# A change to a kernel

A Trainium2 kernel in raw Bass. Each change is traced through the code before it is run; then its result is given, and at the end why.

## The inputs

From the reference program:

~~~python
D_MODEL = 1024
BATCH = 1
SEQ = 1024
DEPTH = 1
DEC_BATCH = 8
DEC_SEQ = 8
PAST_LEN = 8192
PAGE_SIZE = 128
RET_HEADS = 8
RET_DK = 64
RET_DV = D_MODEL // RET_HEADS
RET_CHUNK = 128
ROPE_BASE = 10000.0
LRU_WIDTH = D_MODEL
LRU_BLOCKS = 16
LRU_BW = LRU_WIDTH // LRU_BLOCKS
CONV_W = 4
LRU_C = 8.0
PEER_HEADS = 8
PEER_NKEYS = 128
PEER_N = PEER_NKEYS * PEER_NKEYS
PEER_DKEY = 256
PEER_HALF = PEER_DKEY // 2
PEER_TOPK = 16
PEER_BLOCK = 128
Q_W = RET_HEADS * RET_DK
V_W = RET_HEADS * RET_DV
IN_WIDTH = 2 * Q_W + 2 * V_W + 2 * LRU_WIDTH + 2 * D_MODEL
EPS = 1e-6
kernel_name = "hybrid_retention_rglru_peer_adaln_step"
F32 = jnp.float32
_drawn_inputs = setup_inputs
def setup_inputs(seed: int = 0) -> dict:
    key = jax.random.key(seed)
    ks = jax.random.split(key, 32)
    nrm = lambda k, shape, s: jax.random.normal(k, shape, F32) * s
    gain = lambda k, shape: 1.0 + 0.05 * jax.random.normal(k, shape, F32)
    a0 = jax.random.uniform(ks[17], (DEPTH, LRU_WIDTH), F32, minval=0.9, maxval=0.999)
    return {
        "x_prompt": nrm(ks[0], (BATCH, SEQ, D_MODEL), 1.0),
        "x_sample": nrm(ks[1], (DEC_BATCH, DEC_SEQ, D_MODEL), 1.0),
        "c_prompt": nrm(ks[2], (BATCH, D_MODEL), 1.0),
        "c_sample": nrm(ks[3], (DEC_BATCH, D_MODEL), 1.0),
        "state_ret": nrm(ks[4], (DEPTH, DEC_BATCH, RET_HEADS, RET_DK, RET_DV), 0.5),
        "state_lru": nrm(ks[5], (DEPTH, DEC_BATCH, LRU_WIDTH), 0.5),
        "state_conv": nrm(ks[6], (DEPTH, DEC_BATCH, CONV_W - 1, LRU_WIDTH), 1.0),
        "w_ada": nrm(ks[7], (DEPTH, D_MODEL, 6 * D_MODEL), 0.5 * D_MODEL ** -0.5),
        "b_ada": nrm(ks[8], (DEPTH, 6 * D_MODEL), 0.01),
        "norm1_w": gain(ks[9], (DEPTH, D_MODEL)),
        "w_in": nrm(ks[10], (DEPTH, D_MODEL, IN_WIDTH), D_MODEL ** -0.5),
        "ret_gn_w": gain(ks[11], (DEPTH, V_W)),
        "conv_w": nrm(ks[12], (DEPTH, CONV_W, LRU_WIDTH), CONV_W ** -0.5),
        "conv_b": nrm(ks[13], (DEPTH, LRU_WIDTH), 0.01),
        "lru_wa": nrm(ks[14], (DEPTH, LRU_BLOCKS, LRU_BW, LRU_BW), LRU_BW ** -0.5),
        "lru_ba": nrm(ks[15], (DEPTH, LRU_WIDTH), 0.01),
        "lru_wx": nrm(ks[16], (DEPTH, LRU_BLOCKS, LRU_BW, LRU_BW), LRU_BW ** -0.5),
        "lru_bx": nrm(ks[18], (DEPTH, LRU_WIDTH), 0.01),
        "lru_lambda": jnp.log(a0) - jnp.log1p(-a0),
        "w_out": nrm(ks[19], (DEPTH, D_MODEL, D_MODEL), D_MODEL ** -0.5),
        "norm2_w": gain(ks[20], (DEPTH, D_MODEL)),
        "peer_wq": nrm(ks[21], (DEPTH, D_MODEL, PEER_HEADS * PEER_DKEY), D_MODEL ** -0.5),
        "peer_k1": nrm(ks[22], (DEPTH, PEER_NKEYS, PEER_HALF), PEER_HALF ** -0.5),
        "peer_k2": nrm(ks[23], (DEPTH, PEER_NKEYS, PEER_HALF), PEER_HALF ** -0.5),
        "peer_u": nrm(ks[24], (DEPTH, PEER_N, D_MODEL), D_MODEL ** -0.5),
        "peer_v": nrm(ks[25], (DEPTH, PEER_N, D_MODEL), 1.0),
        "final_norm_w": gain(ks[26], (D_MODEL,)),
    }
def setup_inputs(seed=0):
    import zlib
    import numpy as np
    out = dict(_drawn_inputs(seed))
    spreads = {}
    factors = {'ret_gn_w': 3.738, 'lru_ba': 24.815, 'lru_bx': 8.0}
    for name, (base, spread) in spreads.items():
        noise = np.random.default_rng([zlib.crc32(name.encode()), seed]).standard_normal(out[name].shape)
        drawn = base * np.exp(spread * noise) if base else spread * noise
        out[name] = __import__('jax').numpy.asarray(drawn.astype(out[name].dtype))
    for name, factor in factors.items():
        out[name] = (out[name] * factor).astype(out[name].dtype)
    return out
~~~

## The kernel

This version passes the check below. Parts that the changes do not touch are left out, as marked.

~~~python
import math
from contextlib import ExitStack
import numpy as np
import concourse.bass as bass
from concourse import mybir
F32 = mybir.dt.float32
U32 = mybir.dt.uint32
BF16 = mybir.dt.bfloat16
ALU = mybir.AluOpType
ACT = mybir.ActivationFunctionType
AX = mybir.AxisListType.X
P = 128
D = 1024
KC = D // P
SEQ = 1024
# ... lines 16 to 20 left out
H = 8
# ... lines 22 to 29 left out
NKEY = 128
# ... lines 31 to 33 left out
BANK = 512
STAIRS = ((0, 1, 16, 0), (1, 1, 8, 16), (2, 2, 5, 24), (4, 4, 3, 34), (8, 8, 1, 46))
NCAND = 54
ADA_W = 512
ADA_CH = ADA_W // P
NSLAB = 6 * D // ADA_W
EARLY = (2, 3, 0, 1)
# ... lines 41 to 44 left out
GT = 2 * P
NGRP = SEQ // GT
SG = 0
XG = ((0, GT + TS), (GT + TS, GT), (2 * GT + TS, GT), (3 * GT + TS, GT))
PW = 2 * NKEY
HK = NKEY // 2
VB, SB, VD = 4, 4, 6
QB = P // SB
EB = 4
NSU = H // 2
NUNIT = NGRP * H + NSU
# ... lines 56 to 58 left out
TKU = 17
NU = SEQ + TS
FIRST_Q, LAST_Q = -2, 4 * NGRP - 3
SLOTS = 14
ORDER = (0, 1, 8, 2, 3, 4, 5, 6, 7)
def stages():
# ... lines 65 to 69 left out
    for n, i in enumerate(range(FIRST_Q, LAST_Q + 1)):
        rows.append((i, cuts[n], cuts[n + 1], units[n], units[n + 1], QB))
    return rows
def steps(row):
    _, n0, n1, m0, m1, count = row
    pieces = (m1 - m0) * NPIECE
    for j in range(count):
        yield (range(m0 * NPIECE + pieces * j // count, m0 * NPIECE + pieces * (j + 1) // count),
               range(n0 + (n1 - n0) * j // count, n0 + (n1 - n0) * (j + 1) // count))
def placed():
    done, read = [], []
    for row in stages():
        for pieces, cols in steps(row):
            for x in pieces:
                if x % NPIECE == NPIECE - 1:
                    done.append(cols.start)
                if x % NPIECE == 9:
                    read.append(cols.start)
    return done, read
def tables():
# ... lines 90 to 112 left out
    c = {
# ... lines 114 to 118 left out
        "ident": np.eye(P),
# ... lines 120 to 127 left out
        self.nt = self.n // P
# ... lines 129 to 138 left out
class Chain:
    def __init__(self, eng, sem):
        self.eng, self.sem, self.base, self.k, self.off = eng, sem, 0, 0, None
    def __call__(self, ins):
        self.k += 1
        ins.then_inc(self.sem, 1)
        at = self.base + self.k
        self.eng.wait_ge(self.sem, at if self.off is None else self.off + at)
# ... lines 147 to 154 left out
def program(nc, I, O, S):
    ctx = ExitStack()
    def sem(name):
        return ctx.enter_context(nc.semaphore(name))
    def sb(c, name, shape, dt=F32):
        return c.enter_context(nc.sbuf_tensor(name, shape, dt))
    def bc(ap, axis, shape):
        return ap.unsqueeze(axis).broadcast_to(shape)
    def pslice(z, bank, n):
        return bank[:, n * BANK:n * BANK + z.slices[n][1] - z.slices[n][0]]
    def evac(z, out, bank, func, **kw):
        if z.sample:
            return nc.scalar.activation(out, bank[:, 0:TA], func, **kw)
        two = bank[:, :].rearrange("p (n c) -> p n c", c=BANK)[:, :, 0:CUT]
# ... lines 169 to 172 left out
    with ctx:
        vacc = ctx.enter_context(nc.psum_tensor("vacc", [P, KC, GT], F32))
        scat = [ctx.enter_context(nc.psum_tensor(f"scat{i}", [P, 512], F32)) for i in range(2)]
        tps = ctx.enter_context(nc.psum_tensor("tps", [P, 512], F32))
        nps = ctx.enter_context(nc.psum_tensor("nps", [P, 512], F32))
        vflat = vacc[:, :, :].rearrange("p k t -> p (k t)")
        pj, pk, R = vflat[:, 0:2 * BANK], vflat[:, 2 * BANK:4 * BANK], scat
        dve_chain, act_chain, pool_chain = sem("dve_chain"), sem("act_chain"), sem("pool_chain")
        dl_ = Chain(nc.vector, dve_chain)
# ... lines 182 to 201 left out
        ident = sb(ctx, "ident", [P, P])
# ... lines 203 to 209 left out
        scr = sb(ctx, "scr", [P, 2, 2 * PW])
# ... lines 211 to 218 left out
        oh2 = sb(ctx, "oh2", [P, 2, SB, NKEY], BF16)
        oh1 = sb(ctx, "oh1", [P, EB, SB // 2, HK, 2], BF16)
        oh1w = sb(ctx, "oh1w", [P, 2, 3, SB // 2, HK, 2], BF16)
        e1s, e2s = sb(ctx, "e1s", [P, GT], BF16), sb(ctx, "e2s", [P, GT])
        wpart = sb(ctx, "wpart", [P, GT // SB, 3, SB // 2, 2], BF16)
# ... lines 224 to 232 left out
        scr_, cand_, cid_ = (t[:, :, :].rearrange("p a b -> p (a b)") for t in (scr, cand, cid))
# ... lines 234 to 254 left out
        lruo = carve(e2s, 0, [P, KC, 1 + NB])
# ... lines 256 to 267 left out
        def w_in_load(sp, f, j):
            a, b = (0, CW) if j == 0 else (CW + (j - 1) * P, CW + j * P)
            dst = w_qkv if j == 0 else w_part[j - 1]
            src = I["w_in"][bass.ds(f, 1), :, a:b].rearrange("o (k p) n -> p (o k) n", p=P)
            sp.dma_start(dst[:, :, :], src).then_inc(w_in_sems[j], 16)
        def wab_load(sp, f):
            for q in range(2):
                src = I["wax"][bass.ds(f, 1), 64 * q:64 * q + 64].rearrange("o p a e -> p (o a) e")
                sp.dma_start(wab[64 * q:64 * q + 64, :, 64 * q:64 * q + 64], src).then_inc(wab_in, 16)
        def s0_load(sp, f):
            src = I["state_ret"][:, bass.ds(f, 1)].rearrange("b o k v -> k (b o) v")
            sp.dma_start(S0[:, :, :], src).then_inc(S0_in, 16)
        def slab_load(sp, f):
            src = I["w_ada"][:, bass.ds(f * ADA_W + len(EARLY) * ADA_W, ADA_W)].rearrange("(k p) n -> p k n", p=P)
            sp.dma_start(ada_late[:, :, :], src).then_inc(ada_in[0], 16)
# ... lines 283 to 295 left out
        with nc.Block() as block:
            @block.sync
            def _(sp):
# ... lines 299 to 301 left out
                for dst, src in ((cT, "cT"), (vec, "vec"), (bada, "bada"), (ident, "ident")):
                    sp.dma_start(dst[:], I[src]).then_inc(small_in, 16)
# ... lines 304 to 315 left out
                for dst, src in ((rope_c, "rope_c"), (rope_s, "rope_s"), (dmask, "dmask"), (smask, "smask"), (xi, "xi"),
                                 (zeta, "zeta"), (szeta, "szeta"), (gch, "gch"), (h0, "h0"), (c0, "c0"), (iota, "iota")):
                    sp.dma_start(dst[:], I[src]).then_inc(small_in, 16)
# ... lines 319 to 322 left out
            def _(act):
# ... lines 324 to 335 left out
                def copy_row(i):
# ... lines 337 to 340 left out
                    act.activation(row[u], R[u][0:1 + NB, 0:ADA_W], ACT.Copy).then_inc(row_ready, 1)
# ... lines 342 to 349 left out
                act.activation(rstdB[:, 0:CUT], nps[:, 0:CUT], ACT.Sqrt, bias=epsb[:, 0:1], scale=1.0 / D).then_inc(sd_ready, 1)
                act.activation(rstdB[:, CUT:LATER], tps[:, 0:CUT], ACT.Sqrt, bias=epsb[:, 0:1], scale=1.0 / D).then_inc(sd_ready, 1)
# ... lines 352 to 358 left out
            def _(pe):
                pe.wait_ge(ones_ready, 4)
                pe.wait_ge(act_done, 1)
                def sums(z, lo):
                    for k in range(KC):
                        pe.wait_ge(sq_ready, lo + k + 1)
                        for n, (a, b) in enumerate(z.slices):
                            dst = pslice(z, pj, n) if z.sample else (nps, tps)[n][:, 0:CUT]
# ... lines 367 to 378 left out
                def turn(i):
                    u = i % 2
                    pe.wait_ge(row_ready, i + 1)
                    if i >= 2:
                        pe.wait_ge(mod_read, i - 1)
                    hold(pe)
                    for m in range(ADA_CH):
                        mm = pe.transpose(pk[:, u * 512 + m * 9:u * 512 + (m + 1) * 9], row[u][:, m * P:(m + 1) * P], ident[0:1 + NB, 0:1 + NB])
                    mm.then_inc(row_turned, 1)
# ... lines 388 to 390 left out
                turn(0)
                turn(1)
# ... lines 393 to 395 left out
                turn(2)
                turn(3)
# ... lines 398 to 486 left out
        def mg_load(sp, g, heads):
            n = XG[g][1]
            src = S["mga"] if g == 0 else S["mgb"][:, :, (g - 1) * GT:g * GT]
            sp.dma_start(hn2T[g][:, 0:heads, 0:n], src[0:heads].rearrange("f p t -> p f t")).then_inc(mg_in[g % 2], 16)
# ... lines 491 to 502 left out
        def mixed_high(pe, z, g):
# ... lines 504 to 507 left out
            if g == SG:
                pe.wait_ge(var_free, z.base + H + 1)
                for m in range(KC):
                    for k in range(KC):
                        src = hn2T[g][:, k, GT:] if k < KC - 1 else z.osb[:, GT:]
                        mm = pe.matmul(scat[0][:, m * TS:(m + 1) * TS], wo[:, k, m * P:(m + 1) * P], src, start=(k == 0), stop=(k == KC - 1))
# ... lines 514 to 563 left out
        def tokens_high(act, z, f):
# ... lines 565 to 567 left out
            act.activation(z.tok[:, lo:hi, :], pk[:, 0:(hi - lo) * CW].rearrange("p (t c) -> p t c", c=CW), ACT.Copy).then_inc(pk_free, 1)
        def tokens_low(act, z, f):
# ... lines 570 to 572 left out
            act.activation(z.tok[:, lo:hi, :], pj[:, 0:(hi - lo) * CW].rearrange("p (t c) -> p t c", c=CW), ACT.Copy).then_inc(qkv_ready, 1)
            act.wait_ge(qkv_ready, f + (b + 1))
            act.sem_inc(pj_free, 1)
        def mix_scalar(act, z, f, last):
# ... lines 577 to 579 left out
            if z.sample:
                act.activation(z.xr[:, HIST:HIST + FIRST], pj[:, 0:FIRST], ACT.Copy)
                act.activation(z.xrs[:, :, 0:HIST], c0[:, fs, :].rearrange("p o (b j) -> p (o b) j", j=HIST), ACT.Copy)
                act.activation(z.xrs[:, :, HIST:], seqs(pj[:, FIRST:TA], NS), ACT.Copy).then_inc(xr_ready, 1)
            else:
                act.activation(z.xr[:, 0:HIST], convo[:, fs, 0:HIST].rearrange("p o j -> p (o j)"), ACT.Copy)
                evac(z, z.xr[:, HIST:], pj, ACT.Copy).then_inc(xr_ready, 1)
# ... lines 587 to 628 left out
            for n, (lo, hi) in enumerate(z.slices):
# ... lines 630 to 633 left out
        def qkv_tiles(pe, z, bank, tiles, free, ready):
            pe.wait_ge(*free)
            for t in range(*tiles):
                dst = bank[:, (t - tiles[0]) * CW:(t - tiles[0] + 1) * CW]
# ... lines 638 to 647 left out
        def mix_tensor(pe, z, f, last):
            b = z.base
            use = {"pj": 1, "pk": 1}
            def bank_wait(bank):
                n = 5 if bank == "pj" else 4
                pe.wait_ge(pj_free if bank == "pj" else pk_free, f * n + (n * b + use[bank] + 1))
                use[bank] += 1
            def part(j, bank, s):
                if s >= len(z.slices):
                    return
                if s == 0:
                    pe.wait_ge(w_in_sems[j], f * 16 + (16 * b + 16))
                    bank_wait(bank)
                lo, hi = z.slices[s]
                for k in range(KC):
                    mm = pe.matmul(pslice(z, pj if bank == "pj" else pk, s), w_part[j - 1][:, k, :], z.hnT[:, k, lo:hi], start=(k == 0), stop=(k == KC - 1))
                if s == len(z.slices) - 1:
                    ready, n = (pj_ready, 5) if bank == "pj" else (pk_ready, 4)
                    mm.then_inc(ready, 1)
                    pe.wait_ge(ready, f * n + (n * b + use[bank]))
                    pe.sem_inc(w_used[j], 1)
            def lru_gate(g):
                bank_wait("pj")
                for n, (lo, hi) in enumerate(z.slices):
# ... lines 672 to 682 left out
            def transposes(which, quad):
# ... lines 684 to 687 left out
                for n, (w, t) in enumerate([(which, t) for t in range(*quad)] if which < 2 else [(0, z.nt), (1, z.nt)]):
                    mm = pe.transpose(r[0:DK, n * P:(n + 1) * P], z.qkr[:, t, w, :], ident[:, :])
                mm.then_inc(st_ready, 1)
            def kv(quad):
                r = stage_wait()
                pe.wait_ge(kz_ready, f + (b + 1))
                for n, c in enumerate(range(*quad)):
                    mm = pe.matmul(r[0:DK, n * P:(n + 1) * P], z.kz[:, c, :], z.tok[:, c, P:2 * P], start=True, stop=True)
                mm.then_inc(st_ready, 1)
            def score(quad):
                r = stage_wait()
                pe.wait_ge(qkT_ready, f + (b + 1))
                for n, c in enumerate(range(*quad)):
# ... lines 701 to 721 left out
            def slab_turn():
# ... lines 723 to 725 left out
                for m in range(ADA_CH):
                    mm = pe.transpose(r[:, m * 9:(m + 1) * 9], z.row[:, m * P:(m + 1) * P], ident[0:1 + NB, 0:1 + NB])
                mm.then_inc(st_ready, 1)
            def outp(quad):
                r = stage_wait()
                pe.wait_ge(pT_ready, f + (b + 1))
                for n, c in enumerate(range(*quad)):
# ... lines 733 to 744 left out
            def mean(s, src, wait):
# ... lines 746 to 748 left out
                mm = pe.matmul(r[:, 0:hi - lo], onesm[:, :], src[:, lo:hi], start=True, stop=True)
# ... lines 750 to 806 left out
        def mix_vector(v, z, f, fill):
# ... lines 808 to 935 left out
            for i, (lo, hi) in enumerate(z.slices):
# ... lines 937 to 1026 left out
        sc0 = vbuf[:, :, :].rearrange("p s (h n) -> p (s h) n", n=2 * PW)
        scst = [carve(sqb_, u * 2 * PW, [P, 2 * PW]) for u in range(2)]
# ... lines 1029 to 1031 left out
        done, read = placed()
        wq_in = [sem(f"wq_in{i}") for i in range(4)]
        hn_out, sp_out, sc_in = [sem(f"hn_out{i}") for i in range(2)], [sem(f"sp_out{i}") for i in range(2)], [sem(f"sc_in{i}") for i in range(2)]
        x2_out = sem("x2_out")
        x2_ready, sq_ready2, ssum2, sd2, hn2_ready = (sem(n) for n in ("x2_ready", "sq_ready2", "ssum2", "sd2", "hn2_ready"))
        scaled2, q_ps, qh_ready, s_ps, s_ready, tr_ready, tr_free = (sem(n) for n in ("scaled2", "q_ps", "qh_ready", "s_ps", "s_ready", "tr_ready", "tr_free"))
        tk, dk, pos_ready, hot_ready, idx_ready, max_ready, exp_ready = (sem(n) for n in ("tk", "dk", "pos_ready", "hot_ready", "idx_ready", "max_ready", "exp_ready"))
        landed = [sem(f"landed{i}") for i in range(VD)]
        h_in, v_in = [sem("h_in0"), sem("h_in1")], [sem(f"v_in{i}") for i in range(VB)]
        used, v_used, gelu_ready, tr4_ready, picks_ready, oh_ready, sc_ps, w_evac, vacc_ready, ev_ready = (sem("s4_" + n) for n in (
            "used", "v_used", "gelu_ready", "tr4_ready", "picks_ready", "oh_ready", "sc_ps", "w_evac", "vacc_ready", "ev_ready"))
        x2g_in, sq4_ready, sums_ready, rs_ready, y_ready, y_out, ef_ready, acc_ready, oh2_ready, abs_ready, eq_ready = (sem("s4_" + n) for n in (
            "x2g_in", "sq4_ready", "sums_ready", "rs_ready", "y_ready", "y_out", "ef_ready", "acc_ready", "oh2_ready", "abs_ready", "eq_ready"))
        xs_in, trs_ready, xs_ready, sqs_ready, ns_ready, rss_ready, ys_ready = (sem("s4_" + n) for n in (
            "xs_in", "trs_ready", "xs_ready", "sqs_ready", "ns_ready", "rss_ready", "ys_ready"))
        def batch0(i):
            return (i - FIRST_Q) * QB
        def quarter_place(i):
            return i % 2, 1 if i >= 0 and i % 4 < 2 else 0
        def unit(m):
            if m < NGRP * H:
# ... lines 1053 to 1068 stand in the diff
        with nc.Block() as block:
            @block.sync
            def _(sp):
                def wq_load(j):
                    if j >= 4:
                        sp.wait_ge(q_ps, j - 3)
                    sp.dma_start(wq[j % 4][:, :, :].rearrange("p k n -> p (k n)"), I["wq"][j % (2 * H)]).then_inc(wq_in[j % 4], 16)
                def x2_store(g):
                    c0, n = XG[g]
                    sp.wait_ge(x2_ready, x2_end(g))
                    sp.dma_start(S["x2"][:, :, c0:c0 + n].rearrange("k p t -> p k t"), x2T[g][:, :, 0:n]).then_inc(x2_out, 16)
                def h_load(t):
                    sp.wait_ge(hn_out[t % 2], HN_OUT[t])
                    sp.wait_ge(used, (t - 1) * P)
                    sp.dma_start(htok[:, t % 2, :], S["hn2"][t]).then_inc(h_in[t % 2], 16)
                def v_stream(g, lo, hi):
# ... lines 1085 to 1135 left out
                sp.wait_ge(x2_out, 16 * NGRP)
                x3_load(0)
                sp.wait_ge(tk, (H - 1) * TKU + 10)
                cut, end = 5 * NKEY // VB // 8, NKEY // VB
                for g in range(NGRP):
                    if g < NGRP - 1:
                        h_load(2 * g + 3)
                    v_stream(g, 0, cut)
                    if g < NGRP - 1:
# ... lines 1145 to 1157 left out
                sp.wait_ge(ys_ready, 1)
                sp.dma_start(O["y"][:, :, SEQ:T].rearrange("k p t -> p k t"), xs).then_inc(xs_in, 16)
                y_store(NGRP - 1)
                sp.wait_ge(y_out, 16 * NGRP)
                sp.wait_ge(xs_in, 32)
            @block.gpsimd
            def _(g):
                def products(m, t):
                    g.wait_ge(pos_ready, m + 1)
                    g.tensor_tensor(hot[:, t, :, :], hot[:, t, :, :], bc(cid[:, t, :], 1, [P, TOPK, NCAND]), ALU.mult).then_inc(hot_ready, 1)
                def gather(n, table, t, col):
                    s = n % VD
                    if n >= VD:
                        g.wait_ge(used, n - VD + 1)
                    hold(g)
# ... lines 1173 to 1186 stand in the diff
                    return min(at, G * GT + h * TOPK - 1)
                for t in range(2):
                    products(0, t)
                for n in range(NU):
                    t = n // P
                    if n % TOPK == 0 and t % 2 == 0:
# ... lines 1193 to 1199 stand in the diff
                                products(m, x)
                for n in range(NU, NU + TS):
                    gather(n, I["peer_v"], NT - 1, n - NU)
            @block.vector
            def _(v):
                dl_(v.tensor_copy(iota4[:, :, :], bc(iota[:, :], 2, [P, NKEY, 2])))
                v.sem_inc(sc_ps, 2)
                def residual(g, between=None):
                    x = x2T[g]
                    v.wait_ge(x_in[g % 2], 16 * (g // 2 + 2))
                    for m in range(KC):
                        v.wait_ge(o2_ready, x2_begin(g) + 2 * (m // 2) + 2)
                        v.scalar_tensor_tensor(x[:, m, 0:GT], vacc[:, m, :], g1T[:, m, 0:1], x[:, m, 0:GT], ALU.mult, ALU.add).then_inc(x2_ready, 1)
                        if between is not None:
                            between()
# ... lines 1215 to 1239 left out
                def ids(m):
                    G, h, nt = unit(m)
                    v.wait_ge(hot_ready, 2 * m + 2 if m < NGRP * H else NGRP * H + m + 1)
# ... lines 1243 to 1245 left out
                def soft_low(G):
                    n = 2 * H if G < NGRP else NSU
# ... lines 1248 to 1250 left out
                def soft_high(G):
                    n = 2 * H if G < NGRP else NSU
                    gv = gw[:, G % 2, :, :, :].rearrange("p t h k -> p (t h) k")[:, 0:n, :]
                    v.wait_ge(exp_ready, G + 1)
                    dl_(v.tensor_reduce(gsum[:, 0:n], gv, AX, ALU.add))
                    dl_(v.reciprocal(gsum[:, 0:n], gsum[:, 0:n]))
                    dl_(v.tensor_tensor(gv, gv, bc(gsum[:, 0:n], 2, [P, n, TOPK]), ALU.mult))
                def piece(x):
                    m, p = divmod(x, NPIECE)
                    G, h, nt = unit(m)
                    at = m * TKU
                    src = sc0[:, h, :] if G == 0 else scr[:, m % 2, :]
                    src = src.rearrange("p (t u n) -> p t u n", u=2, n=NKEY)
                    vals, idxs = gw[:, G % 2, :, h, :], bp
                    if p < 10:
# ... lines 1266 to 1271 stand in the diff
                            ids(m - 1)
                        v.wait_ge(tk, at + p)
                        hold(v)
                        for t in range(nt):
                            a, ix, sr = tv[:, u, t, :], ti[:, u, t, :], src[:, t, u, :]
                            if r == 0:
                                ins = v.max(a[:, 0:8], sr)
                            elif r == 1:
                                ins = v.max_index(ix[:, 0:8], a[:, 0:8], sr)
                            elif r == 2:
                                ins = v.match_replace(sr, a[:, 0:8], sr, LOW)
                            elif r == 3:
                                ins = v.max(a[:, 8:16], sr)
                            else:
                                ins = v.max_index(ix[:, 8:16], a[:, 8:16], sr)
                        ins.then_inc(tk, 1)
                    elif p == 10:
                        v.wait_ge(tk, at + 10)
                        v.tensor_copy(tf[:, :, 0:nt, :], ti[:, :, 0:nt, :])
                        pairs(cand, tv[:, 0, :, :], tv[:, 1, :, :], nt).then_inc(tk, 1)
                    elif p == 11:
                        v.wait_ge(tk, at + 11)
# ... lines 1294 to 1296 left out
                        ins.then_inc(tk, 1)
                        v.wait_ge(tk, at + 12)
# ... lines 1299 to 1301 left out
                        ins.then_inc(tk, 1)
                    elif p == 12:
                        v.wait_ge(tk, at + 13)
# ... lines 1305 to 1307 left out
                        ins.then_inc(tk, 1)
                        v.wait_ge(tk, at + 14)
# ... lines 1310 to 1312 left out
                        ins.then_inc(tk, 1)
                    elif p == 13:
                        v.wait_ge(tk, at + 15)
# ... lines 1316 to 1318 left out
                        ins.then_inc(tk, 1)
                    elif p == 14:
                        v.wait_ge(tk, at + 16)
                        v.tensor_copy(bpf[:, 0:nt, :], bp[:, 0:nt, :])
                        pairs(cid, tf[:, 0, :, :], tf[:, 1, :, :], nt).then_inc(tk, 1)
                    else:
                        v.wait_ge(tk, at + 17)
                        shp = [P, nt, TOPK, NCAND]
                        v.tensor_tensor(hot[:, 0:nt, :, :], iota[:, 0:NCAND].unsqueeze(1).unsqueeze(1).broadcast_to(shp), bc(bpf[:, 0:nt, :], 3, shp), ALU.is_equal).then_inc(pos_ready, 1)
                        if m % H == H - 1 or m == NUNIT - 1:
                            soft_low(G)
                def dot(n):
# ... lines 1331 to 1333 left out
                    elif c == 0:
# ... lines 1335 to 1338 left out
                    s, c = n % VD, n - NU
                    if c == 0:
                        dl_(v.memset(acc[:, :], 0.0))
                    v.wait_ge(used, n)
                    v.wait_ge(landed[s], 16 * (n // VD + 1))
                    v.scalar_tensor_tensor(acc[:, :], rows[:, s, :], dots[(NT - 1) % 3][:, c:c + 1], acc[:, :], ALU.mult, ALU.add).then_inc(used, 1)
                def tile_weights(t, n):
                    w = gw[:, (t // 2) % 2, t % 2, :, :].rearrange("p h k -> p (h k)")
                    v.wait_ge(gelu_ready, t + 1)
                    return v.tensor_tensor(dots[t % 3][:, 0:n], dots[t % 3][:, 0:n], w[:, 0:n], ALU.mult)
                def picks_low(t):
                    u = t % 2
                    e = eidx[:, (t // 2) % 2, u, :]
                    n = [ef[:, w, :].bitcast(U32) for w in range(2)]
                    v.tensor_scalar(n[0], e, 7, None, ALU.logical_shift_right)
                    dl_(v.tensor_scalar(n[1], e, NKEY - 1, None, ALU.bitwise_and))
# ... lines 1355 to 1367 stand in the diff
                        ins = v.tensor_copy(part, d4)
                        if j < 2:
                            dl_(ins)
                            dl_(v.tensor_tensor(d4, d4, part, ALU.subtract))
                    ins.then_inc(picks_ready, 1)
                    v.wait_ge(picks_ready, t + 1)
                def tile_picks(t):
                    picks_low(t)
                    picks_high(t)
                def quarter(row):
                    i = row[0]
                    u, half = quarter_place(i)
                    for j, (pieces, cols) in enumerate(steps(row)):
                        b, h = batch0(i) + j, j % 2
                        if b == 6 * SB:
                            scale(3)
                        if j % EB == 0:
                            k = slice(u * P + j * SB, u * P + (j + EB) * SB)
                            shp = [P, EB * SB // 2, HK, 2]
                            if b:
                                v.wait_ge(oh_ready, b)
                            v.tensor_tensor(oh1[:, :, :, :, :].rearrange("p q a k n -> p (q a) k n"), bc(iota4[:, half * HK:(half + 1) * HK, :], 1, shp),
                                            bc(e1s[:, k].rearrange("p (a n) -> p a n", n=2), 2, shp), ALU.is_equal).then_inc(eq_ready, 1)
                            v.wait_ge(eq_ready, b // EB + 1)
                        v.wait_ge(sc_ps, b + 1)
                        shp = [P, 3, SB // 2, HK, 2]
# ... lines 1394 to 1414 left out
                def mixed_step(at):
                    for x in at[0]:
                        piece(x)
                    for n in at[1]:
                        dot(n)
                plan = stages()
# ... lines 1421 to 1423 left out
                for at in steps(plan[0]):
                    mixed_step(at)
                for at in steps(plan[1]):
                    mixed_step(at)
# ... lines 1428 to 1430 left out
                for u in range(2):
                    v.wait_ge(sp_out[u], 16 * (NSU // 2))
                v.memset(zB.la[:, 0:1], 0.0)
                for half in range(2):
                    if half:
                        ids(H - 1)
                    slots = steps(plan[2 + half])
                    for f in range(half * H // 2, (half + 1) * H // 2):
                        mix_vector(v, zB, f, lambda: mixed_step(next(slots)))
                residual(1)
                v.wait_ge(lo_out, 32)
                soft_high(0)
                picks_low(0)
                slots = steps(plan[4])
                residual(2, lambda: mixed_step(next(slots)))
                picks_high(0)
# ... lines 1447 to 1455 stand in the diff
                for row in plan[7:]:
                    i = row[0]
                    g, q = divmod(i, 4)
                    quarter(row)
                    if i >= 0 and q == 3:
                        finish(g)
                    if i == 10:
                        ids(NUNIT - 1)
                    if i == 11:
                        soft_high(NGRP)
                        tile_weights(NT - 1, TS).then_inc(ef_ready, 1)
                        v.wait_ge(ef_ready, NT)
                    if i == 12:
                        dl_(v.tensor_tensor(sel, ident[:, 0:TS], ident[:, TS:P], ALU.add))
                        v.wait_ge(used, NU + TS)
# ... lines 1471 to 1480 left out
                a4 = tps[:, :].rearrange("p (k b t) -> p k b t", k=KC, t=NS)
                dl_(v.tensor_tensor(ps.rearrange("p k (b t) -> p k b t", t=NS), a4, bc(g2T[:, :, 1:1 + NB], 3, [P, KC, NB, NS]), ALU.mult))
                v.tensor_tensor(xs, xs, ps, ALU.add).then_inc(xs_ready, 1)
                norm(NGRP - 2)
# ... lines 1485 to 1488 left out
                finish(NGRP - 1)
                norm(NGRP - 1)
            @block.scalar
            def _(act):
# ... lines 1493 to 1503 left out
                def root2(g):
                    act.wait_ge(ssum2, g + 1)
                    n = XG[g][1]
                    act.activation(rstd2[:, 0:n], nps[:, 0:n], ACT.Sqrt, bias=epsb[:, 0:1], scale=1.0 / D).then_inc(sd2, 1)
                def shift2(g):
                    for k in range(KC):
                        act.wait_ge(scaled2, x2_begin(g) + k + 1)
                        act.activation(hn2T[g][:, k, 0:GT], hn2T[g][:, k, 0:GT], ACT.Identity, bias=sh2T[:, k, 0:1]).then_inc(hn2_ready, 1)
                def query(g, h, u):
                    act.wait_ge(q_ps, 16 * g + 2 * h + u + 1)
                    if h or g:
                        act.wait_ge(s_ps, scored(8 * g + h - 1) + 1)
                    ins = act.activation(qh[u][:, :], scat[u][:, 0:GT], ACT.Copy)
                    if g == SG:
                        ins = act.activation(qs[:, u, h % NSU, h // NSU, :], scat[u][:, GT:GT + TS], ACT.Copy)
                    ins.then_inc(qh_ready, 1)
                def scores(m):
                    act.wait_ge(s_ps, scored(m) + 1)
                    G, h, nt = unit(m)
# ... lines 1523 to 1529 stand in the diff
                    act.activation(scst[at % 2][:, 0:n], tps[:, lo:lo + n], ACT.Copy).then_inc(s_ready, 1)
                    act.wait_ge(s_ready, scored(m) + 1)
                    act.dma_start(S["sc"][spilled(m)][:, 0:n], scst[at % 2][:, 0:n]).then_inc(sp_out[at % 2], 16)
                def turned(g, t):
                    act.wait_ge(tr_ready, turns(g, t) + 1)
                    if g == 0:
                        act.activation(htok[:, t, :], turn_bank(g, t), ACT.Copy).then_inc(tr_free, 1)
                        return
                    if HN_OUT[2 * g + t] > 16:
                        act.wait_ge(hn_out[t], HN_OUT[2 * g + t] - 16)
                    act.activation(stg[t][:, :], turn_bank(g, t), ACT.Copy).then_inc(tr_free, 1)
                    act.wait_ge(tr_free, turns(g, t) + 1)
                    act.dma_start(S["hn2"][2 * g + t], stg[t][:, :]).then_inc(hn_out[t], 16)
                def turned_sample():
                    act.wait_ge(tr_ready, 2 * SG + 3)
                    act.activation(stg[0][0:TS, :], vflat[0:TS, 0:D], ACT.Copy).then_inc(tr_free, 1)
# ... lines 1546 to 1548 left out
                def expo(G):
                    n = 2 * H if G < NGRP else NSU
# ... lines 1551 to 1556 left out
                def hot2(b0, u, i, q):
# ... lines 1558 to 1560 left out
                    for n in range(SB):
                        k = i * (VB * SB) + (u * P + q * SB + n)
                        ins = act.activation(oh2[:, h, n, :], iota[:, :], ACT.Abs, bias=e2s[:, bass.ds(k, 1)], scale=-1.0)
# ... lines 1564 to 1566 left out
                def evacuate(b0, u, half, i, q, banks=scat):
                    act.wait_ge(sc_ps, b0 + i * VB + (q + 3))
                    act.activation(W[:, half * HK:(half + 1) * HK, bass.ds(i * (VB * SB) + (u * P + q * SB), SB)],
                                   banks[q % 2][:, 0:SB * HK].rearrange("p (t e) -> p e t", t=SB), ACT.Copy).then_inc(w_evac, 1)
                def quarter(i, between=None):
# ... lines 1572 to 1575 left out
                    act.wait_ge(picks_ready, tile + 1)
# ... lines 1577 to 1596 left out
                def root(g):
                    act.wait_ge(sums_ready, 2 * g + 2)
                    act.activation(rs4[:, :], nps[:, 0:GT], ACT.Sqrt, bias=epsb[:, 0:1], scale=1.0 / D).then_inc(rs_ready, 1)
# ... lines 1600 to 1612 left out
                def later(x):
                    if x == 3:
                        squares2(3)
                    elif x == 11:
                        root2(2)
                    elif x == 14:
                        shift2(2)
                def first_hot2(b):
                    act.wait_ge(picks_ready, b // QB + 1)
                    hot2(0, 0, 0, b)
                def scattered(x):
                    if x == 10:
                        root2(3)
                    for b in (2 * x, 2 * x + 1):
                        evacuate(0, 0, 0, 0, b, first_scat)
# ... lines 1628 to 1636 left out
                for m in range(NGRP * H, NUNIT):
# ... lines 1638 to 1640 left out
                for u in range(2):
                    act.wait_ge(sp_out[u], 16 * (NSU // 2))
                tokens_high(act, zB, 0)
                tokens_low(act, zB, 0)
                with act.Fori(0, H - 1) as f:
                    mix_scalar(act, zB, f, False)
                mix_scalar(act, zB, H - 1, True)
                expo(0)
                gelu(0)
                squares2(1)
                root2(1)
                squares2(2)
                shift2(1)
                gelu(1)
                cross(1, later)
                first_hot2(0)
                first_hot2(1)
                act.wait_ge(x2_out, 16 * NGRP)
                cross(2, scattered)
# ... lines 1660 to 1666 stand in the diff
                        expo(g + 1)
                    quarter(4 * g, (lambda: squares(g - 1, 0)) if g else None)
                    if not last:
                        gelu(2 * g + 2)
                    quarter(4 * g + 1, (lambda: squares(g - 1, 1)) if g else None)
                    if not last:
                        quarter(4 * g + 2, (lambda: root(g - 1)) if g else None)
                        gelu(2 * g + 3)
                        if g == NGRP - 2:
                            expo(NGRP)
                        quarter(4 * g + 3)
                        if g == NGRP - 2:
                            gelu(NT - 1, TS)
                root(NGRP - 2)
                act.wait_ge(xs_ready, 1)
                act.activation(sqb[:, 0:2, :].rearrange("p a t -> p (a t)"), htok[:, 0, 0:512], ACT.Square).then_inc(sqs_ready, 1)
                act.wait_ge(ns_ready, 1)
                act.activation(rss[:, :], nps[:, 0:TS], ACT.Sqrt, bias=epsb[:, 0:1], scale=1.0 / D).then_inc(rss_ready, 1)
                squares(NGRP - 1, 0)
                squares(NGRP - 1, 1)
                root(NGRP - 1)
            @block.tensor
            def _(pe):
# ... lines 1690 to 1698 left out
                def sum_squares(g):
                    n = XG[g][1]
                    for k in range(KC):
                        pe.wait_ge(sq_ready2, 2 * g + k // 4 + 1)
                        mm = pe.matmul(nps[:, 0:n], ones[:, :], hn2T[g][:, k, 0:n], start=(k == 0), stop=(k == KC - 1))
# ... lines 1704 to 1715 left out
                def scores(m):
                    G, h, nt = unit(m)
                    pe.wait_ge(s_ready, scored(m))
                    if G < NGRP:
                        pe.wait_ge(small_in, 256)
                        pe.wait_ge(qh_ready, 2 * m + 2)
                        for t in range(nt):
                            for u in range(2):
                                lo = t * PW + u * NKEY
                                mm = pe.matmul(tps[:, lo:lo + NKEY], qh[u][:, t * P:(t + 1) * P], keys[:, u, :], start=True, stop=True)
                    else:
                        for u in range(2):
                            lo = (h % 2) * PW + u * NKEY
                            mm = pe.matmul(tps[:, lo:lo + NKEY], qs[:, u, h, :, :].rearrange("p w t -> p (w t)"), keys[:, u, :], start=True, stop=True)
                    mm.then_inc(s_ps, 1)
                def turned(g, t):
                    if g == 1:
                        pe.wait_ge(x2_ready, x2_end(3))
                    elif g:
                        pe.wait_ge(tr_free, turns(g, t))
                    hold(pe)
                    for j in range(KC):
                        mm = pe.transpose(turn_bank(g, t)[:, j * P:(j + 1) * P], hn2T[g][:, j, t * P:(t + 1) * P], ident[:, :])
                    mm.then_inc(tr_ready, 1)
                def turned_sample():
                    pe.wait_ge(tr_free, 2 * SG + 2)
                    hold(pe)
# ... lines 1743 to 1755 stand in the diff
                    pe.wait_ge(oh_ready, b + 1)
                    pe.wait_ge(oh2_ready, b + 2)
                    pe.wait_ge(w_evac, b + 1)
                    for n in range(SB):
                        for j in range(3):
                            mm = pe.matmul(banks[h][:, n * HK:(n + 1) * HK], oh2[:, h, n, :], oh1w[:, h, j, n // 2, :, n % 2], start=(j == 0), stop=(j == 2), skip_group_check=True)
                    mm.then_inc(sc_ps, 1)
                def quarter(i4, scattering):
                    g, q4 = divmod(i4, 4)
                    def block_steps(i, clear):
                        for s in range(VB):
                            pe.wait_ge(v_in[s], g * (16 * NKEY // VB) + i * 16 + (q4 * (16 * QB // VB) + 16))
                            e1 = slice(s, s + 1) if clear else bass.ds(i * VB + (q4 * QB + s), 1)
                            for k in range(KC):
                                if clear and s == 0 and g and k % 2 == 0:
# ... lines 1771 to 1783 left out
                def sums(g, p):
                    pe.wait_ge(sq4_ready, 2 * g + p + 1)
                    for k in range(KC // 2):
                        mm = pe.matmul(nps[:, 0:GT], ones[:, :], sqb[:, k, :], start=(p == 0 and k == 0), stop=(p == 1 and k == KC // 2 - 1), skip_group_check=True)
                    mm.then_inc(sums_ready, 1)
                def cross(g, between):
                    for h in range(H):
                        query(g, h, 0)
                        between(2 * h)
                        if h:
                            scores(8 * g + h - 1)
                        query(g, h, 1)
                        between(2 * h + 1)
                        if h == 2:
                            turned(g, 0)
                        if h == (2 if g == 1 else 3):
# ... lines 1800 to 1808 stand in the diff
                    for b in (2 * x, 2 * x + 1):
                        batch(b, b, first_scat)
                    if x == 9:
                        sum_squares(3)
                sum_squares(0)
                cross(0, lambda x: None)
                turned_sample()
                for m in range(NGRP * H, NUNIT):
                    scores(m)
                pe.wait_ge(tr_free, 2 * SG + 3)
                pe.wait_ge(qh_ready, 16)
                qkv_high(pe, zB, 0)
                qkv_low(pe, zB, 0)
                with pe.Fori(0, H - 1) as f:
                    mix_tensor(pe, zB, f, False)
                mix_tensor(pe, zB, H - 1, True)
                mixed_high(pe, zB, 1)
                mixed(2)
                turn(0)
# ... lines 1828 to 1832 left out
                pe.wait_ge(s_ready, NUNIT)
                pe.wait_ge(tr_free, NT)
                for g in range(NGRP):
                    last = g == NGRP - 1
# ... lines 1837 to 1840 left out
                    if not last:
                        turn(2 * g + 2)
# ... lines 1843 to 1845 left out
                    if last:
                        pe.wait_ge(acc_ready, 1)
                        for k in range(KC):
                            mm = pe.matmul(tps[:, k * TS:(k + 1) * TS], acc[:, k * P:(k + 1) * P], sel, start=True, stop=True)
# ... lines 1850 to 1852 left out
                    if last:
                        pe.wait_ge(sqs_ready, 1)
                        pe.wait_ge(rs_ready, NGRP - 1)
                        for k in range(KC):
                            mm = pe.matmul(nps[:, 0:TS], ones[:, :], sqb[:, 0:2, :].rearrange("p a t -> p (a t)")[:, k * TS:(k + 1) * TS], start=(k == 0), stop=(k == KC - 1))
                        mm.then_inc(ns_ready, 1)
                    else:
                        turn(2 * g + 3)
# ... lines 1861 to 1863 left out
                sums(NGRP - 1, 0)
                sums(NGRP - 1, 1)
# ... lines 1866 to 1869 left out
SCRATCH = {"mga": (KC, P, TA), "mgb": (KC, P, LATER), "st": (H, DK, P), "x2": (KC, P, T), "hn2": (NT, P, D), "sc": (NUNIT - H, P, 2 * PW)}
def kernel(**inputs):
# ... lines 1872 to 1899 left out
    I = {k: nc.dram_tensor(f"in_{k}", v.shape, F32, kind="ExternalInput").ap() for k, v in arrays.items()}
    O = {k: nc.dram_tensor(f"out_{k}", s, F32, kind="ExternalOutput").ap() for k, s in OUTS.items()}
    S = {k: nc.dram_tensor(f"scratch_{k}", s, F32, kind="Internal").ap() for k, s in SCRATCH.items()}
# ... lines 1903 to 1910 left out
~~~

## The check

Each version is built for the chip and then run in the instruction-level simulator with its race detector on. The run must end, and the outputs must be finite and agree with the reference within bounds. A version can fail by a data race, a semaphore race, a deadlock, NaN or inf, wrong values, a read of memory that it has not written, or a refusal by the build. The simulator fills memory that was never written with NaN and refuses most reads of bytes that still belong to an earlier tile.

## Change 1, to the kernel above

~~~diff
--- before.py
+++ after.py
@@ -1053,16 +1053,18 @@
                 return m // H, m % H, 2
             return NGRP, m - NGRP * H, 1
         def spilled(m):
-            return m - H
+            return m - H - 2
         def scored(m):
             return m if m < H else H + m - NGRP * H if m >= NGRP * H else m + NSU
+        def copied(m):
+            return scored(m) - H - (2 if m < NGRP * H else 0)
         def x2_end(g):
             return 8 * (g + 1) + (1 if g >= SG else 0)
         def x2_begin(g):
             return 8 * g + (1 if g > SG else 0)
         def turn_bank(g, t):
             return vflat[:, 0:D] if g > 1 else vflat[:, t * D:(t + 1) * D]
-        first_scat = [vflat[:, (2 + h) * BANK:(2 + h) * BANK + SB * HK] for h in range(2)]
+        first_scat = [vflat[:, (2 + h) * BANK:(3 + h) * BANK] for h in range(2)]
         def turns(g, t):
             return 2 * g + t + (1 if g > SG else 0)
         HN_OUT = {2: 48, 3: 16, 4: 64, 5: 32, 6: 80, 7: 48, 8: 32}
@@ -1173,14 +1175,12 @@
                     g.indirect_dma_start(rows[:, s, :], None, table[:, :], bass.IndirectOffsetOnAxis(ap=eidx[:, (t // 2) % 2, t % 2, col:col + 1], axis=0)).then_inc(landed[s], 16)
                 def reload(m):
                     j, n = spilled(m), unit(m)[2] * PW
-                    if j >= 2:
-                        g.wait_ge(tk, (m - 2) * TKU + 10)
-                    at = scored(m) - H
+                    g.wait_ge(tk, (m - 2) * TKU + 10)
+                    at = copied(m)
                     g.wait_ge(sp_out[at % 2], 16 * (at // 2 + 1))
                     g.dma_start(scr[:, m % 2, 0:n], S["sc"][j][:, 0:n]).then_inc(sc_in[m % 2], 16)
                 def reload_at(m):
-                    j = spilled(m)
-                    return 2 * P - 1 if j < 2 else min(read[m - 2] + 8, done[m - 1] + 1)
+                    return min(read[m - 2] + 8, done[m - 1] + 1)
                 def product_at(m, x):
                     G, h, _ = unit(m)
                     at = min(done[m] + VD + 1 + 2 * x, read[m + 1] + VD - 2 if m + 1 < NUNIT else NU - 1)
@@ -1193,7 +1193,7 @@
                         g.wait_ge(idx_ready, (t // 2) * H + (n % P) // TOPK + 1)
                     gather(n, I["peer_u"], t, n % P)
                     for m in range(1, NUNIT):
-                        if m + 1 >= H and m + 1 < NUNIT and n == reload_at(m + 1):
+                        if m + 1 >= H + 2 and m + 1 < NUNIT and n == reload_at(m + 1):
                             reload(m + 1)
                         for x in range(unit(m)[2]):
                             if n == product_at(m, x):
@@ -1266,6 +1266,8 @@
                         u, r = divmod(p, 5)
                         if p == 0 and G == 0:
                             v.wait_ge(s_ready, m + 1)
+                        elif p == 0 and m < H + 2:
+                            v.wait_ge(s_ready, scored(m) + 1)
                         elif p == 0:
                             v.wait_ge(sc_in[m % 2], 16 * (spilled(m) // 2 + 1))
                         if p == 8 and m and m != H:
@@ -1355,13 +1357,13 @@
                     for w in range(2):
                         v.tensor_copy(ef[:, w, :], n[w])
                     tile_weights(t, P).then_inc(ef_ready, 1)
-                def picks_high(t):
+                def picks_high(t, bank=tps):
                     u, d = t % 2, dots[t % 3]
                     v.wait_ge(tr4_ready, t + 1)
                     us = slice(u * P, (u + 1) * P)
-                    v.tensor_copy(e1s[:, us], tps[:, P:2 * P])
-                    v.tensor_copy(e2s[:, us], tps[:, 2 * P:3 * P])
-                    dl_(v.tensor_copy(d[:, :], tps[:, 0:P]))
+                    v.tensor_copy(e1s[:, us], bank[:, P:2 * P])
+                    v.tensor_copy(e2s[:, us], bank[:, 2 * P:3 * P])
+                    dl_(v.tensor_copy(d[:, :], bank[:, 0:P]))
                     for j in range(3):
                         part = wpart[:, u * QB:(u + 1) * QB, j, :, :].rearrange("p b a n -> p b (a n)")
                         d4 = d[:, :].rearrange("p (b n) -> p b n", n=SB)
@@ -1447,9 +1449,10 @@
                 scale(1)
                 residual(3, lambda: mixed_step(next(slots)))
                 picks_low(1)
-                picks_high(1)
-                for at in steps(plan[5]):
+                for n, at in enumerate(steps(plan[5])):
                     mixed_step(at)
+                    if n == 7:
+                        picks_high(1, first_scat[0])
                 scale(2)
                 for at in steps(plan[6]):
                     mixed_step(at)
@@ -1523,7 +1526,10 @@
                     if G == 0:
                         act.activation(sc0[:, h, :], tps[:, :], ACT.Copy).then_inc(s_ready, 1)
                         return
-                    at, n = scored(m) - H, nt * PW
+                    if m < H + 2:
+                        act.activation(scr[:, m % 2, :], tps[:, :], ACT.Copy).then_inc(s_ready, 1)
+                        return
+                    at, n = copied(m), nt * PW
                     if at >= 2:
                         act.wait_ge(sp_out[at % 2], 16 * (at // 2))
                     lo = 0 if G < NGRP else (h % 2) * PW
@@ -1660,7 +1666,7 @@
                 cross(3, lambda x: scattered(16 + x))
                 for u in range(2):
                     act.wait_ge(hn_out[u], HN_OUT[6 + u])
-                    act.wait_ge(sp_out[u], 16 * ((NUNIT - H) // 2))
+                    act.wait_ge(sp_out[u], 16 * ((NUNIT - H - 2) // 2))
                 for g in range(NGRP):
                     last = g == NGRP - 1
                     if not last:
@@ -1743,13 +1749,13 @@
                     for j in range(KC):
                         mm = pe.transpose(vflat[0:TS, j * P:(j + 1) * P], hn2T[SG][:, j, GT:], ident[:, :])
                     mm.then_inc(tr_ready, 1)
-                def turn(t):
+                def turn(t, bank=tps):
                     pe.wait_ge(ef_ready, t + 1)
                     if t:
                         pe.wait_ge(picks_ready, t)
                     hold(pe)
                     for w, src in enumerate((dots[t % 3][:, :], ef[:, 0, :], ef[:, 1, :])):
-                        mm = pe.transpose(tps[:, w * P:(w + 1) * P], src, ident[:, :])
+                        mm = pe.transpose(bank[:, w * P:(w + 1) * P], src, ident[:, :])
                     mm.then_inc(tr4_ready, 1)
                 def batch(b, q, banks=scat):
                     h = q % 2
@@ -1800,9 +1806,8 @@
                             turned(g, 1)
                     scores(8 * g + 7)
                 def later(x):
-                    if x == 1:
-                        turn(1)
-                        pe.wait_ge(picks_ready, 2)
+                    if x == 5:
+                        turn(1, first_scat[0])
                     elif x == 9:
                         sum_squares(2)
                 def scattered(x):
~~~

### Trace

**Step 1. The diff, in order.**
- `spilled` becomes `m - H - 2`. The new `copied(m)` numbers the spill DMAs.
- `first_scat[h]` widens from SB*HK = 256 columns to a full 512-column bank: vflat 1024:1536 and 1536:2048.
- `reload` waits on `tk` always and takes its count from `copied`. `reload_at` loses its `2 * P - 1` case.
- The gpsimd loop starts reloads at m + 1 = 10.
- `piece` waits on `s_ready` for units 8 and 9.
- `picks_high(t, bank=tps)` reads from `bank`.
- On the vector engine, `picks_high(1, first_scat[0])` moves to after step 7 of `plan[5]`.
- ACT `scores` writes units 8 and 9 straight into `scr[:, m % 2, :]`.
- ACT's closing wait on `sp_out` becomes 16 * 13.
- PE `turn(t, bank=tps)` writes into `bank`.
- PE `later` runs `turn(1, first_scat[0])` at x == 5 instead of `turn(1)` at x == 1, and drops `pe.wait_ge(picks_ready, 2)`.

**Step 2. Spill numbering.** H = 8, NGRP = 4, NSU = 4, so NUNIT = 36. For the sample units 32 to 35, `scored` is 8 to 11 and `copied` is 0 to 3. For unit 10, `scored` is 14 and `copied` is 14 - 8 - 2 = 4. For unit 20 it is 14, and for unit 31 it is 25. The counts 0 to 25 are therefore gapless, 13 per semaphore, which matches `16 * ((NUNIT - H - 2) // 2)` = 208. Rows of `S["sc"]` run from `spilled(10)` = 0 to `spilled(35)` = 25, inside 28 rows. Written and reloaded rows both use `spilled(m)`.

**Step 3. Reload waits.** Unit 10 has at = 4 and waits `sp_out[0]` >= 48. The sample units gave 32 and unit 10's own spill gives 48. Unit 11 has at = 5 and waits `sp_out[1]` >= 48. The vector side waits `sc_in[0]` >= 16 for unit 10 and >= 32 for unit 12, one DMA each. Unit 35 has spilled = 25, so it waits `sc_in[1]` >= 208 after 13 loads. These agree. Each spill also waits for the previous one on its semaphore (`if at >= 2`), so two DMAs never share a count.

**Step 4. Direct copies of units 8 and 9.** Can the vector read `scr` before ACT wrote it? ACT increments `s_ready` once per `scores`: 8 for group 0, 12 after the samples, 13 for unit 8 and 14 for unit 9. The piece waits `scored(8) + 1` = 13 and `scored(9) + 1` = 14, carried by the copies themselves. The copy takes tps 0:512 and `scr` holds 2 * PW = 512 columns, so the shape fits. Reload of unit 10 overwrites slot 0 after `tk` >= 8 * 17 + 10 = 146, when unit 8's first ten pieces are done. Other views carved from `scr_` are in left-out lines. `cross(1)` on ACT comes after `mix_scalar` for zB, but a late reader of such a view cannot be ruled in or out.

**Step 5. Could reloads stall gpsimd?** `reload_at(10)` = min(read[8] + 8, done[9] + 1). The tk value for unit 8 is produced by pieces placed with column read[8]. The gathers that the vector needs for it are below that column, and these are issued before the reload blocks. No cycle appears here.

**Step 6. PE order in `cross(1, later)`.** For h = 2 the calls are: `query(1, 2, 0)`, `later(4)`, `scores(9)`, `query(1, 2, 1)`, `later(5)`, then `if h == 2: turned(g, 0)`, then `if h == (2 if g == 1 else 3): turned(g, 1)`. So `later(5)` = `turn(1, first_scat[0])` comes immediately before `turned(1, 0)` and `turned(1, 1)`.

`turn(1, ...)` waits `ef_ready` >= 2 and `picks_ready` >= 1, then writes bank columns 0:384, which are vflat 1024:1408. Is the bank free at that moment? `ef_ready` 2 comes from `picks_low(1)`, after `residual(3)` finished reading vacc. That closes the earlier user.

**Step 7. Who may overwrite the bank before it is read?** `turn_bank(1, 1)` has g = 1, not above 1, so it is `vflat[:, t * D:(t + 1) * D]` = 1024:2048. Its transposes j = 0 to 3 write vflat 1024:1536, exactly `first_scat[0]`. `turn_bank(1, 0)` is 0:1024 and does no harm.

What does `turned(1, 1)` wait for? With g == 1 it runs `pe.wait_ge(x2_ready, x2_end(3))` = 33. That count is reached at the end of `residual(3)`, before `picks_low(1)`. The `elif g` branch on `tr_free` is skipped. The old `pe.wait_ge(picks_ready, 2)` is gone. The body of `hold` is left out, but it receives only the engine and no count tied to the picks.

**Step 8. The reader.** The vector runs `residual(3)`, `picks_low(1)`, then eight `mixed_step` calls of `plan[5]`, and only then `picks_high(1, first_scat[0])`. That waits `tr4_ready` >= 2, given by `turn(1)`'s last transpose, and copies `bank[:, P:2 * P]`, `bank[:, 2 * P:3 * P]` and `bank[:, 0:P]`. `tr4_ready` orders the read after `turn(1)`, but nothing orders it before `turned(1, 1)`.

Could the opposite order be enforced, making this a settled wrong value? Any tile 2 dots in `plan[5]` may wait for a load of hn2[2], which stems from `turned(1, 0)`. That precedes `turned(1, 1)` on the PE queue and says nothing about its end. A wait on tile 3's load or on unit 10's scores would be needed, and none is visible before `picks_high`. The plan's cuts are left out, so that stays a small doubt.

**Step 9. Consequence.** A TensorE write and a VectorE read of one bank, all quadrants, are unordered. The Trainium skill's PSUM page says such a pair on a bank × quadrant raises a collision and that software must guard it by semaphore. PE normally runs ahead by eight mixed steps, so the picks would also be replaced by hn2 values. e1s, e2s and the weights of tile 1 would then be wrong.

**Step 10. The remaining places.** `batch(b, b, first_scat)` still writes only n * HK columns up to 256, and ACT `evacuate` still slices 0:SB * HK, so widening changes neither. `scattered` starts in `cross(2)`. All three `picks_high` copies from `bank` are PSUM reads with SBUF outputs, legal on VectorE. Each copy has one PSUM input. PE's wait on `ef_ready` 2 at x = 5 depends on vector work for earlier tiles. ACT's `gelu(1)` stands before `cross(1)`, so no cycle arises.

**Step 11. Weighing.** The spill renumbering and the direct copies hold on the printed lines. The shared bank does not: `turned(1, 1)` may write vflat 1024:1536 while `picks_high(1, first_scat[0])` has yet to read it, with the only guarding wait removed. The detector should meet this as a race before any output is compared. Wrong values are the second possibility, if some hidden wait orders the overwrite first.

Verdict before the run: it fails with a data race (chance of passing: 5 in 100).

### Result

The version failed with a data race.

~~~text
PsumBankConflict: PSUM bank conflict (core 0): DVE READ(vacc) and the earlier PE WRITE(vacc) both use PSUM bank 2, partitions 0-31, and nothing orders them: the earlier instruction is PE instruction #2938 and engine DVE is only synchronized with PE instructions through #2926.
Prior Instruction I-24808 :  PE Matmult out=[dt.float32@vacc_set+1408:[[2048, 128], [1, 128]]] in=[dt.float32@ident_set:[[128, 128], [1, 128]], dt.float32@W_set+2944:[[32768, 128], [1, 128]]] start_tensor_calc=True stop_tensor_calc=True is_transpose=True tile_size=(128, 128) tile_position=(0, 0) 
Current Instruction I-10747 : DVE TensorCopy wait:S[s4_tr4_ready]>=2 out=[dt.bfloat16@e1s_set+128:[[256, 128], [1, 128]]] in=[dt.float32@vacc_set+1152:[[2048, 128], [1, 128]]] 
~~~

## Trying a fix

Steps 6 to 8 found this fault. The PE write at `vacc_set+1408` is transpose j = 3 of `turned(1, 1)`; the DVE read at +1152 is `bank[:, P:2 * P]`. #2926 fits the end of `turn(1)`, twelve transposes before #2938. The repair tried here puts one use after the other.

~~~diff
--- before.py
+++ after.py
@@ -1807,5 +1807,6 @@
                     scores(8 * g + 7)
                 def later(x):
-                    if x == 5:
+                    if x == 8:
+                        pe.wait_ge(tr_free, turns(1, 1) + 1)
                         turn(1, first_scat[0])
                     elif x == 9:
~~~

`turn(1)` now follows `turned(1, 1)`, and `tr_free` >= 5 counts two copies of group 0, one sample copy and two of group 1, so ACT has read the bank. The next printed writer is `batch` in `cross(2)`, behind `oh_ready`. PE never waits for the late picks, which avoids a new cycle. At x == 8 ACT likely has reached both copies. Unseen readers of the memory of `scr`, from the direct copies, remain the main risk. Chance of passing: 73 in 100.

The patched version passed the check.

The run confirms that the patched version passes; it was not run on a chip. The patch cures the fault and keeps the bank and the late read. It gives up the earlier `turn(1)`, which now also waits for ACT's copies. "PE never waits for the late picks" is false: `turn(2)` runs `pe.wait_ge(picks_ready, t)` with t = 2. ACT's place at x == 8 was guessed from left-out lines.

## Why change 1 failed

The rule is that accesses by two engines to one PSUM bank in the same 32-partition quadrant must be ordered, directly or through a chain of semaphores; it comes from the message and the Trainium skill's PSUM page. Before the change the picks lay in `tps`, and `pe.wait_ge(picks_ready, 2)` held PE until they were read. A chip can be harmed too (not run): the page reports collisions with wrong reads, and j = 0 to 2 destroy the picks when they land before the read, even without overlap in time.

The trace in hindsight. The forecast was right. Step 7 decided it, with step 6 for the call order and step 8 for the late reader. The result settles step 8's doubt about a hidden order: the message says that nothing orders the two accesses. Step 4's doubt about views carved from `scr_`, and step 5's placement of the reloads, rested on left-out lines; the patched version keeps those edits, so the simulator raised no objection there. Step 9's "PE normally runs ahead by eight mixed steps" is a guess that the verdict does not need. No second fault showed in the run of the patched version.

To carry over. When a PSUM result moves to another bank and its read is delayed, list every access to that bank and quadrant by another engine between the result's write and its read or later, through all aliases such as `turn_bank`. For each, find the order that puts it behind the read, or move it ahead of the result's write, as the patch does.
